# A change to a kernel

A Trainium2 kernel in raw Bass. Each change is traced through the code before it is run; then its result is given, and at the end why.

## The inputs

From the reference program:

~~~python
D_MODEL = 1024
BATCH = 1
SEQ = 256
DEPTH = 2
CTX_LEN = 256
GRID_W = 64
N_DIR = 2
N_BRANCH = 3
BRANCH_WIDTH = 512
RMS_EPS = 1e-6
NEG_INF = -1e30
RWKV_HEAD = 64
RWKV_HEADS = BRANCH_WIDTH // RWKV_HEAD
RWKV_DECAY_LORA = 64
RWKV_A_LORA = 64
RWKV_V_LORA = 32
RWKV_G_LORA = 128
RWKV_LNX_EPS = 64e-5
NA_HEAD = 64
NA_HEADS = BRANCH_WIDTH // NA_HEAD
NA_WIN_R = 8
NA_WIN_C = 16
NA_QC = 16
NA_BAND = NA_QC + NA_WIN_C
NA_NCB = GRID_W // NA_QC
MLSTM_HEADS = 4
MLSTM_DQK = 64
MLSTM_DV = BRANCH_WIDTH // MLSTM_HEADS
MLSTM_CHUNK = 64
GATE_CAP = 15.0
ROPE_ROT = MLSTM_DQK // 4
ROPE_BASE = 10000.0
N_EXPERTS = 64
TOP_K = 8
N_GROUPS = 8
TOPK_GROUPS = 4
D_EXPERT = 128
D_SHARED = 256
ROUTED_SCALE = 2.5
RWKV_COLS = 3 * BRANCH_WIDTH + N_DIR * RWKV_DECAY_LORA + N_DIR * RWKV_A_LORA + RWKV_G_LORA
NA_COLS = 3 * BRANCH_WIDTH
MLSTM_QK = MLSTM_HEADS * MLSTM_DQK
MLSTM_COLS = 2 * MLSTM_QK + 2 * BRANCH_WIDTH + 2 * N_DIR * MLSTM_HEADS
GATE_COLS = N_BRANCH * D_MODEL
~~~

The reference program's inputs, by name, type and shape:

~~~text
x: float32 [1, 256, 1024]
c: float32 [1, 1024]
ctx: float32 [1, 256, 1024]
c_ctx: float32 [1024]
w_ada: float32 [2, 1024, 6144]
b_ada: float32 [2, 6144]
norm1_g: float32 [2, 1024]
norm2_g: float32 [2, 1024]
w_in: float32 [2, 1024, 8080]
rw_mu: float32 [2, 1920]
rw_w0: float32 [2, 2, 512]
rw_w2: float32 [2, 2, 64, 512]
rw_a0: float32 [2, 2, 512]
rw_a2: float32 [2, 2, 64, 512]
rw_k_k: float32 [2, 512]
rw_k_a: float32 [2, 512]
rw_r_k: float32 [2, 8, 64]
rw_g2: float32 [2, 128, 512]
rw_lnx_g: float32 [2, 512]
rw_lnx_b: float32 [2, 512]
rw_v0: float32 [1, 512]
rw_v1: float32 [1, 512, 32]
rw_v2: float32 [1, 32, 512]
na_qn_g: float32 [2, 64]
na_kn_g: float32 [2, 64]
na_rpb: float32 [2, 8, 15, 31]
ml_i_bias: float32 [2, 2, 4]
ml_f_bias: float32 [2, 2, 4]
ml_norm_g: float32 [2, 512]
w_branch: float32 [2, 3, 512, 1024]
w_out: float32 [2, 1024, 1024]
moe_router: float32 [2, 1024, 64]
moe_bias: float32 [2, 64]
moe_w_gate: float32 [2, 64, 1024, 128]
moe_w_up: float32 [2, 64, 1024, 128]
moe_w_down: float32 [2, 64, 128, 1024]
sh_w_gate: float32 [2, 1024, 256]
sh_w_up: float32 [2, 1024, 256]
sh_w_down: float32 [2, 256, 1024]
~~~

## The kernel

This version passes the check below. Parts that the changes do not touch are left out, as marked.

~~~python
from contextlib import ExitStack
import numpy as np
import concourse.bass as bass
from concourse import mybir
F32 = mybir.dt.float32
U32 = mybir.dt.uint32
ALU = mybir.AluOpType
ACT = mybir.ActivationFunctionType
AX = mybir.AxisListType
P = 128
D = 1024
KD = D // P
SEQ = 256
CTX = 256
T = CTX + SEQ
DEPTH = 2
C = 512
KC = C // P
GRID_W = 64
HD = 64
HEADS = C // HD
L = 64
# ... lines 23 to 26 left out
E_ROUTED = 64
# ... lines 28 to 43 left out
DECAY = float(np.exp(-0.5))
LEVELS = (1, 2, 4, 8, 16, 32)
R_T, K_T, V_T, WD_T, AD_T, GD_T, GATE_T = 0, 4, 8, 12, 13, 14, 15
NQ_T, NK_T, MQ_T, MK_T, MO_T = 0, 4, 8, 10, 12
PAR = {}
def _par_layout():
    at = 0
# ... lines 51 to 59 left out
    at = 0
# ... lines 61 to 69 left out
def constants():
    c = np.zeros((P, NCST), np.float32)
    def put(name, a):
        at, n = CST[name]
# ... lines 74 to 76 left out
    half = np.arange(P) // HD
# ... lines 78 to 82 left out
    inv = (np.float32(10000.0) ** (-np.arange(16, dtype=np.float32) / np.float32(16))).astype(np.float32)
# ... lines 84 to 116 left out
class Signal:
    def __init__(self, sem, base=0):
        self.sem = sem
        self.base = base
    def at(self, n):
        return self.base + n
    def advance(self, n):
        self.base += n
# ... lines 125 to 142 left out
    def cst(self, name, rows=P):
        at, n = CST[name]
        return self.cst_sb[0:rows, at:at + n]
    def par(self, l, name, rows=P):
        at, n = PAR[name]
# ... lines 148 to 153 left out
    at, g = {2: (1, "n1"), 3: (1, "n1"), 8: (4, "n2"), 9: (4, "n2")}[b]
    for s in range(2):
        last = dve.scalar_tensor_tensor(
            out=k.mod[:, l, s, b * 4:(b + 1) * 4], in0=k.mod[:, l, s, b * 4:(b + 1) * 4], scalar=1.0,
            in1=k.par(l, g)[:, b * 4 - at * KD:(b + 1) * 4 - at * KD], op0=ALU.add, op1=ALU.mult)
# ... lines 159 to 176 left out
        last = pe.matmul(out, k.gate_ring[:, v % k.slots, c], h[:, c], start=c == 0, stop=c == KD - 1)
# ... lines 178 to 190 left out
def stage_start(nc, k, x, h, pr):
# ... lines 192 to 197 left out
    with ExitStack() as ctx:
# ... lines 199 to 205 left out
        ps = ctx.enter_context(nc.psum_tensor("mod_ps", [P, 2, 512], F32))
# ... lines 207 to 209 left out
        with nc.Block(no_gpsimd_drain=True) as block:
# ... lines 211 to 222 left out
            def _(act):
# ... lines 224 to 230 left out
                for j in range(ADA_FIRST):
# ... lines 232 to 234 left out
                    act.activation(row[:, j % 2], ps[:, j % 2, 0:P], ACT.Copy).then_inc(row_out.sem, 1)
# ... lines 236 to 241 left out
            def _(pe):
# ... lines 243 to 249 left out
                def turn(j):
                    pe.wait_ge(row_out.sem, row_out.at(j + 1))
                    pe.transpose(psT[:, j, 0:P], row[:, j % 2], k.cst("ident")).then_inc(turned.sem, 1)
# ... lines 253 to 263 left out
            def _(dve):
                dve.memset(ps[:], 0.0).then_inc(zeroed.sem, 1)
# ... lines 266 to 272 left out
                for b in range(ADA_FIRST):
                    dve.wait_ge(turned.sem, turned.at(b + 1))
# ... lines 275 to 292 left out
        def sb(name, shape):
            return ctx.enter_context(nc.sbuf_tensor(f"rt_{name}{l}", shape, F32))
# ... lines 295 to 301 left out
        self.bank = self.psT[:].rearrange("p s (q c) n -> p (s q) (c n)", q=2)
# ... lines 303 to 307 left out
def stage_norm(nc, k, l, x, h, t0, rt, xg, more_xg, sw):
# ... lines 309 to 314 left out
    M = len(segments) * E_ROUTED
    psScore, psBias = rt.bank[:, 1, 0:N], rt.bank[:, 0, 0:1]
    BY_DVE = 2
    with ExitStack() as ctx:
# ... lines 319 to 322 left out
        ps = ctx.enter_context(nc.psum_tensor(f"norm_ps{l}", [P, 512], F32))
# ... lines 324 to 329 left out
        with nc.Block(no_gpsimd_drain=True) as block:
            @block.sync
            def _(sp):
# ... lines 333 to 336 left out
                sp.dma_start(xg[:, 1:], xg[:, 0:1].broadcast_to([P, ROWS_AHEAD[l] - 3, D])).then_inc(k.cleared.sem, 16)
                sp.dma_start(more_xg, xg[:, 0:1].broadcast_to([P, 2, D])).then_inc(k.cleared.sem, 16)
            @block.scalar
            def _(act):
# ... lines 341 to 346 left out
                act.activation(rstd[:, t0:T], rstd[:, t0:T], ACT.Exp, scale=-0.5).then_inc(root_done.sem, 1)
# ... lines 348 to 416 left out
def stage_projection(nc, k, l, h, pr, pn, vna, vml):
    NBLK, NB = 10, 6
# ... lines 419 to 427 left out
    with ExitStack() as ctx:
        ps = ctx.enter_context(nc.psum_tensor(f"win_ps{l}", [P, NB, 512], F32))
        psA = ctx.enter_context(nc.psum_tensor(f"win_psA{l}", [P, 512], F32))
# ... lines 431 to 436 left out
        with nc.Block(no_gpsimd_drain=True) as block:
# ... lines 438 to 457 left out
            def _(pe):
# ... lines 459 to 469 left out
                def turn(a):
# ... lines 471 to 473 left out
                    pe.transpose(psT[:, 0:P], row[:, a % 2], k.cst("ident")).then_inc(ada_turned.sem, 1)
# ... lines 475 to 499 left out
            def _(act):
                def row_out(a):
# ... lines 502 to 504 left out
                    act.activation(row[:, a % 2], psA[:, 0:P], ACT.Copy).then_inc(ada_out.sem, 1)
                for n in range(4 * NBLK):
                    act.wait_ge(tile_done.sem, tile_done.at(n + 1))
                    if n < 36:
                        dst = (pr if n < 16 else pn if n < 32 else vna)[:, n % (16 if n < 32 else 4), first(n):T]
                        act.activation(dst, ps[:, n % NB, first(n):T], ACT.Copy).then_inc(tile_out.sem, 1)
                    else:
                        act.activation(vml[:, n % 4, :, 0:P], ps[:, n % NB].rearrange("p (h v) -> p h v", h=ML_HEADS),
                                       ACT.Copy).then_inc(tile_out.sem, 1)
# ... lines 514 to 518 left out
            def _(dve):
# ... lines 520 to 522 left out
                if NA:
# ... lines 524 to 526 left out
                    dve.memset(psA[:], 0.0).then_inc(zeroed.sem, 1)
# ... lines 528 to 581 left out
def stage_projection_by_seven(nc, k, l, h, pr, pn, vna, vml):
    NBLK, NB = 10, 8
# ... lines 584 to 599 left out
    first_of, pair_of, ends, bank = [], [], [], 0
# ... lines 601 to 610 left out
    with ExitStack() as ctx:
        def sb(name, shape):
            return ctx.enter_context(nc.sbuf_tensor(f"win_{name}{l}", shape, F32))
        ps = ctx.enter_context(nc.psum_tensor(f"win_ps{l}", [P, NB, 512], F32))
# ... lines 615 to 643 left out
        with nc.Block(no_gpsimd_drain=True) as block:
# ... lines 645 to 683 left out
            def _(act):
                for u, (pair, j, m) in enumerate(units):
                    q, n = first_of[u], 4 * j + m
                    act.wait_ge(done.sem, done.at(q + 1))
                    if pair:
                        if pair_of[u] >= 2:
                            act.wait_ge(taken.sem, taken.at(pair_of[u] - 1))
                        act.activation(p1[:, pair_of[u] % 2], ps[:, q % NB, 0:256], ACT.Copy).then_inc(act_out.sem, 1)
# ... lines 692 to 754 left out
def stage_attention(nc, k, l, pn, vna, h1):
# ... lines 756 to 758 left out
    NU = len(units)
# ... lines 760 to 770 left out
    with ExitStack() as ctx:
        def sb(name, shape):
            return ctx.enter_context(nc.sbuf_tensor(f"na_{name}{l}", shape, F32))
# ... lines 774 to 790 left out
        if NF:
            psG = ctx.enter_context(nc.psum_tensor(f"na_psG{l}", [P, T - c0], F32))
# ... lines 793 to 795 left out
        with nc.Block(no_gpsimd_drain=True) as block:
# ... lines 797 to 811 left out
            def _(act):
                for i in range(NP):
                    act.activation(ksq[:, i], pn[:, NK_T + i], ACT.Square).then_inc(sq_done.sem, 1)
# ... lines 815 to 821 left out
                for i in range(NP):
                    act.wait_ge(logged.sem, logged.at(i + 1))
                    act.activation(rk[:, i], rk[:, i], ACT.Exp, scale=-0.5).then_inc(rk_done.sem, 1)
                act.wait_ge(logged.sem, logged.at(NP + 1))
                act.activation(rq[:, qt0:4], rq[:, qt0:4], ACT.Exp, scale=-0.5).then_inc(rq_done.sem, 1)
# ... lines 827 to 832 left out
                def turned_out(v):
                    for e in range(2):
# ... lines 835 to 838 left out
                        act.activation(pt[:, e, 0:n], psT[:, e, 0:n], ACT.Copy).then_inc(pt_out.sem, 1)
# ... lines 840 to 859 left out
            def _(dve):
# ... lines 861 to 873 left out
                def scores_out(v):
# ... lines 875 to 878 left out
                    for e in range(2):
                        bank, scale = 2 * (v % 2) + e, rq[:, qt, 2 * hp + e:2 * hp + e + 1]
# ... lines 881 to 981 left out
def stage_mlstm(nc, k, l, pr, pn, vml, h1):
# ... lines 983 to 993 left out
    with ExitStack() as ctx:
        def sb(name, shape):
            return ctx.enter_context(nc.sbuf_tensor(f"ml_{name}{l}", shape, F32))
# ... lines 997 to 1020 left out
        psA = pp("psA", [P, 3, 512])
# ... lines 1022 to 1041 left out
        with nc.Block(no_gpsimd_drain=True) as block:
# ... lines 1043 to 1061 left out
            def _(act):
# ... lines 1063 to 1086 left out
                for u, (h, d) in enumerate(units):
# ... lines 1088 to 1100 left out
                    act.activation(bs[:, d, c0:T], psB[:, c0:T], ACT.Copy).then_inc(bs_done.sem, 1)
# ... lines 1102 to 1125 left out
            def _(dve):
# ... lines 1127 to 1153 left out
                def argue(u):
                    h, d = units[u]
                    dve.wait_ge(bs_done.sem, bs_done.at(u + 1))
                    dve.tensor_tensor(arg[:, d, c0:T].rearrange("p (j n) -> p j n", n=P),
                                      bs[:, d, c0:T].rearrange("p (j n) -> p j n", n=P),
                                      tri[:, d].unsqueeze(1).broadcast_to([P, NQ, P]), ALU.add).then_inc(arg_done.sem, 1)
# ... lines 1160 to 1212 left out
            def _(pe):
# ... lines 1214 to 1226 left out
                for i in range(6):
                    src = g[:, i * P:(i + 1) * P] if i < 4 else gc[:, (i - 4) * P:(i - 3) * P]
# ... lines 1229 to 1286 left out
def stage_rwkv_features(nc, k, l, pr, pn, sg, aa, kk, ka, g, h):
# ... lines 1288 to 1299 left out
    NT = len(order)
# ... lines 1301 to 1311 left out
    with ExitStack() as ctx:
        def sb(name, shape):
            return ctx.enter_context(nc.sbuf_tensor(f"rf_{name}{l}", shape, F32))
# ... lines 1315 to 1327 left out
        ps = ctx.enter_context(nc.psum_tensor(f"rf_ps{l}", [P, 4, 512], F32))
        psK = ctx.enter_context(nc.psum_tensor(f"rf_psK{l}", [P, 2, 512], F32))
        psG = ctx.enter_context(nc.psum_tensor(f"rf_psG{l}", [P, 2, 512], F32))
# ... lines 1331 to 1337 left out
        with nc.Block(no_gpsimd_drain=True) as block:
            @block.sync
            def _(sp):
# ... lines 1341 to 1346 left out
                else:
                    sp.wait_ge(shifted.sem, shifted.at(VS + KC))
                    sp.dma_start(k.d_vf, pr[:, V_T:V_T + KC]).then_inc(vf_moved.sem, 16)
# ... lines 1350 to 1359 left out
            def _(act):
# ... lines 1361 to 1403 left out
                for c in range(KC):
                    act.wait_ge(klogged.sem, klogged.at(c + 1))
                    act.activation(sq[:, c], sq[:, c], ACT.Exp, scale=-0.5).then_inc(kroot_done.sem, 1)
# ... lines 1407 to 1415 left out
            def _(dve):
# ... lines 1417 to 1445 left out
                def sums(n):
# ... lines 1447 to 1497 left out
            def _(pe):
# ... lines 1499 to 1512 left out
                for n, (kind, d, c) in enumerate(jobs):
# ... lines 1514 to 1523 left out
                    if kind in "wa":
                        src, wt = (pr[:, WD_T], w2) if kind == "w" else (pr[:, AD_T], a2)
# ... lines 1526 to 1530 left out
                    elif kind == "v1":
                        pe.wait_ge(shifted.sem, shifted.at(VS + KC))
                        for i in range(KC):
                            last = pe.matmul(ps[0:32, n % 4], v1[:, i], pr[:, V_T + i], start=i == 0, stop=i == KC - 1)
# ... lines 1535 to 1540 left out
        for x, n in zip((w_in, mix_done, sum_done, own_done, shifted, act_done, lora_done, lora_out, vf_moved, kk_raw,
                         ksq_done, ksum_done, kclamped, klogged, kroot_done, kk_done, ka_done, saved),
                        (16, 1, NT, NT, NT, 2, len(jobs), G, 16, KC, KC, KC, KC, KC, KC, KC, KC, 32)):
            x.advance(n)
        end_ahead(k, NF)
# ... lines 1546 to 1552 stand in the diff
    NCH = SEQ // L
    NST = T // L
    NV = T // P
    late = l == DEPTH - 1
    outs = range(NCH if late else 0, NST)
    with ExitStack() as ctx:
        def sb(name, shape):
            return [ctx.enter_context(nc.sbuf_tensor(f"sc_{name}{l}{d}", shape, F32)) for d in range(2)]
# ... lines 1561 to 1567 stand in the diff
        room = h[:].rearrange("p c t -> p (c t)").rearrange("p (b d o c n) -> p b d o c n", b=2, d=2, o=2, c=KC)
# ... lines 1569 to 1589 stand in the diff
        psS = [half(d, 2, 1) for d in range(2)]
        psY = [half(d, 3, 0) for d in range(2)]
        def chunk(d, n):
            seg, i = n // NCH, n % NCH
            return seg * NCH + (i if d == 0 else NCH - 1 - i)
        def columns(d, n):
            return slice(chunk(d, n) * L, (chunk(d, n) + 1) * L)
        def w(eng, d, name, n, count=1):
            s = sem[d][name]
            eng.wait_ge(s.sem, s.at(count + (n - (outs.start if name == "rows" else 0)) * per_step[name]))
        def y_read(n):
            return 1 + len(range(outs.start, max(n, outs.start)))
        eye = k.cst("eye").unsqueeze(1).broadcast_to([P, KC, L])
        with nc.Block(no_gpsimd_drain=True) as block:
            @block.scalar
            def _(act):
                def exponentials(d, n):
                    if n:
# ... lines 1608 to 1634 stand in the diff
                def step(n):
                    for m in range(1, 5):
                        for d in range(2):
                            copied(d, n, m)
# ... lines 1639 to 1643 left out
                                token_major(d, n)
                    if n + 2 < NST:
                        exponentials(0, n + 2)
                    for d in range(2):
# ... lines 1648 to 1654 stand in the diff
                        if n in outs:
                            w(act, d, "rows", n)
                            act.activation(y[:, d, :, chunk(d, n), 0:L], psY[d], ACT.Copy
                                           ).then_inc(sem[d]["yout"].sem, 1)
                        if n + 1 < NST:
# ... lines 1660 to 1662 left out
                for j in range(NV):
                    values(j)
                for d in range(2):
                    copied(d, 0, 0)
                for n in range(NST):
                    step(n)
                act.wait_ge(bonus_done.sem, bonus_done.at(1))
            def operands(eng, d, n):
                col = columns(d, n)
                w(eng, d, "exps", n)
                eng.tensor_tensor(bb[d][:], kk[:, :, col], aa[:, d, :, col], ALU.mult)
                eng.tensor_tensor(kd[d][:], ka[:, :, col], aa[:, d, :, col], ALU.mult)
                eng.drain()
                eng.tensor_tensor(kd[d][:], kd[d][:], pr[:, K_T:K_T + KC, col], ALU.add)
# ... lines 1677 to 1684 stand in the diff
                for b in range(2):
# ... lines 1686 to 1696 stand in the diff
                    f = j // NCH * NCH + max(j % NCH, NCH - 1 - j % NCH)
                    for d in range(2):
                        w(pool, d, "queries", f)
                    col = slice(j * L, (j + 1) * L)
# ... lines 1701 to 1709 left out
                    pool.tensor_tensor(both, both, k.par(l, "rk").unsqueeze(2).broadcast_to([P, KC, L]), ALU.mult)
                    pool.drain()
                    pool.tensor_tensor(kk[:, :, col], both, pr[:, R_T:R_T + KC, col], ALU.mult)
# ... lines 1713 to 1722 left out
            def _(dve):
                for d in range(2):
                    dve.memset(S[d][:], 0.0).then_inc(sem[d]["state"].sem, 1)
                    dve.memset(k.scratch[:, d:d + 1], 0.0).then_inc(sem[d]["yout"].sem, 1)
                dve.drain()
                def level_mask(d, m):
                    lev = k.cst(f"lev{d}").rearrange("p (m n) -> p m n", m=6)[:, m]
# ... lines 1730 to 1743 stand in the diff
                def inverse(d, n):
                    w(dve, d, "nn", n, 6)
                    dve.tensor_tensor(NT[d][:].rearrange("p (b c) n -> p b c n", b=2), psI[d],
                                      eye.rearrange("p (b c) n -> p b c n", b=2), ALU.add).then_inc(sem[d]["inv"].sem, 1)
                def masks(d, n):
                    if n < 2:
                        dve.wait_ge(filled.sem, filled.at(n + 1))
                    w(dve, d, "mats", n)
                    kept = k.cst(f"mra{d}").unsqueeze(1).broadcast_to([P, KC, P]).bitcast(U32)
                    for o in range(2):
                        last = dve.copy_predicated(M[n % 2][d][:, o], kept, psA[d][:, o])
                    last.then_inc(sem[d]["masked"].sem, 1)
                def add_products(d, n):
                    w(dve, d, "s", n)
                    dve.tensor_tensor(S2[d][:], S[d][:], psS[d], ALU.add)
# ... lines 1759 to 1765 stand in the diff
                        for d in range(2):
                            factor(d, n, m + 1)
                        if n + 1 < NST:
                            (rows_query if m % 2 else key_query)((m - 1) // 2, n + 1)
# ... lines 1770 to 1786 stand in the diff
                    operands(dve, d, 0)
                dve.wait_ge(filled.sem, filled.at(1))
                for d in range(2):
                    first_factor(d, 0)
                    masks(d, 0)
                for d in range(2):
                    factor(d, 0, 1)
                for n in range(NST):
                    step(n)
            @block.tensor
            def _(pe):
                heads = [(h, h // 2, (h % 2) * HD) for h in range(HEADS)]
                def values(j):
# ... lines 1800 to 1806 stand in the diff
                    w(pe, d, "feats", n)
                    if n:
# ... lines 1809 to 1820 stand in the diff
                    w(pe, d, "xi", n, m + 1)
                    if m:
                        w(pe, d, "wtout", n, m)
                    else:
                        w(pe, d, "masked", n)
# ... lines 1826 to 1835 stand in the diff
                            pe.matmul(psW[d][to:to + HD, hp], wt, x, start=True, stop=True)
                    def backward(hp, out):
                        for r in (0, HD):
                            to, wt, x = operands_of(hp, r)
                            last = pe.matmul(out[to:to + HD], x, wt, start=True, stop=True)
                        return last
                    if m < 5:
# ... lines 1843 to 1851 stand in the diff
                    else:
                        for hp in range(KC // 2):
                            for b in range(2):
                                last = backward(hp + b * KC // 2, psI[d][:, b, hp])
                    last.then_inc(sem[d]["nn"].sem, 1)
                def between(d, n, m):
# ... lines 1858 to 1860 left out
                    elif m == 1:
                        w(pe, d, "state", n)
                        pe.wait_ge(sem[d]["yout"].sem, sem[d]["yout"].at(y_read(n)))
                        for h, hp, r in heads:
# ... lines 1865 to 1905 stand in the diff
                def rows_of_state(d, n):
                    if n in outs:
                        for h, hp, r in heads:
                            last = pe.matmul(psY[d][r:r + HD, hp], S[d][r:r + HD, hp], ra[n % 2][d][r:r + HD, hp, 0],
                                             start=False, stop=hp == KC - 1)
                        last.then_inc(sem[d]["rows"].sem, 1)
                def step(n):
# ... lines 1913 to 1921 stand in the diff
                        rows_of_chunk(d, n)
                    for d in range(2):
                        if n + 1 < NST:
# ... lines 1925 to 1936 stand in the diff
                    step(n)
        for d in range(2):
            for n in names:
                if n == "yout":
# ... lines 1941 to 1948 stand in the diff
        filled.advance(2)
def stage_rwkv_readout(nc, k, l, pr, bonus, g, y, h, late_gates):
    (y_sum, mean_ps, cen, sq_done, var_ps, logged, root_done, bon_ps, bon_out, scaled, affine, out_done, h_in) = k.signals(
        "ro_ysum", "ro_mean", "ro_centred", "ro_sq", "ro_var", "ro_log", "ro_root", "ro_bonus", "ro_bonus_out", "ro_scaled",
# ... lines 1953 to 1955 left out
    def rows(d, c):
        return y[:, d, c, t0 // L:T // L, 0:L]
    def blocks(t):
        return t.rearrange("p (n l) -> p n l", l=L)
    with ExitStack() as ctx:
        def sb(name, n):
            return ctx.enter_context(nc.sbuf_tensor(f"ro_{name}{l}", [P, n, N], F32))
# ... lines 1963 to 1966 left out
        psV = ctx.enter_context(nc.psum_tensor(f"ro_psV{l}", [P, KC, 512], F32))
        psB = ctx.enter_context(nc.psum_tensor(f"ro_psB{l}", [P, 2, 512], F32))
        with nc.Block(no_gpsimd_drain=True) as block:
# ... lines 1970 to 1975 left out
            def _(dve):
# ... lines 1977 to 1982 left out
                for c in range(KC):
                    dve.wait_ge(bon_ps.sem, bon_ps.at(c + 1))
                    dve.tensor_tensor(t1[:, c], psB[:, c % 2, 0:N], pr[:, V_T + c, t0:T], ALU.mult).then_inc(bon_out.sem, 1)
# ... lines 1986 to 1996 left out
            def _(act):
# ... lines 1998 to 2004 left out
                for c in range(KC):
                    act.wait_ge(logged.sem, logged.at(c + 1))
                    act.activation(root[:, c], root[:, c], ACT.Exp, scale=-0.5).then_inc(root_done.sem, 1)
# ... lines 2008 to 2014 left out
            def _(pe):
# ... lines 2016 to 2028 left out
                for c in range(KC):
                    pe.wait_ge(sq_done.sem, sq_done.at(c + 1))
                    pe.matmul(psV[:, c, 0:N], k.cst("blk"), sq[:, c], start=True, stop=True).then_inc(var_ps.sem, 1)
# ... lines 2032 to 2041 left out
def stage_merge(nc, k, l, pr, pn, x, h, late_gates, t0, x_source):
# ... lines 2043 to 2047 left out
    NG, NB = 3 * KD, 3 * KC
# ... lines 2049 to 2052 left out
    with ExitStack() as ctx:
# ... lines 2054 to 2058 left out
        psG = ctx.enter_context(nc.psum_tensor(f"mg_psG{l}", [P, 3, 512], F32))
        psY = ctx.enter_context(nc.psum_tensor(f"mg_psY{l}", [P, 3, 512], F32))
# ... lines 2061 to 2174 left out
def stage_moe(nc, k, l, x, t0, gj, ring, h, rt, xg, more_y):
# ... lines 2176 to 2178 left out
    NH, NP, NU, UNITS = expert_units(l)
# ... lines 2180 to 2190 left out
    (table, ht_late, rows_clear, waited, turned, xt_out, xg_done, xs_done, xa_done, flipped, flip_out, y_done, out0, out1, next_list,
     next_ps, next_out) = k.signals("xp_table", "ht_late", "xp_clear", "xp_waited", "xp_turned", "xp_xt", "xp_gu", "xp_sig", "xp_act", "xp_flip",
                          "xp_flip_out", "xp_y", "xp_out0", "xp_out1", "xp_next", "xp_next_ps", "xp_next_out", fresh=True)
    with ExitStack() as ctx:
        def sb(name, shape, dt=F32):
            return ctx.enter_context(nc.sbuf_tensor(f"rt_{name}{l}", shape, dt))
# ... lines 2197 to 2203 left out
        tok = sb("tok", [P, NU], U32)
# ... lines 2205 to 2242 left out
        psT, bank = rt.psT, rt.bank
        psG = ctx.enter_context(nc.psum_tensor(f"xp_psG{l}", [P, 2, 512], F32))
        psY = ctx.enter_context(nc.psum_tensor(f"xp_psY{l}", [P, 2, 512], F32))
# ... lines 2246 to 2253 left out
        psU = (psG, psY)
# ... lines 2255 to 2273 left out
        with nc.Block(no_gpsimd_drain=True) as block:
# ... lines 2275 to 2301 left out
            def _(pool):
                pool.memset(k.scratch[:, 0:1], 0.0).then_inc(y_done.sem, NU)
                pool.memset(k.scratch[:, 1:2], 0.0).then_inc(turned.sem, AHEAD)
# ... lines 2305 to 2317 left out
                def gather(r, u):
                    pool.wait_ge(turned.sem, rows_free(r, u))
# ... lines 2320 to 2348 left out
            def _(pe):
                for tt in range(NTT):
                    half = rt.halves[tt * P // CTX]
# ... lines 2352 to 2421 left out
                with pe.Fori(0, R) as r:
                    def turn(u):
# ... lines 2424 to 2428 left out
                        last.then_inc(turned.sem, 1)
# ... lines 2430 to 2443 left out
                    def flip(u):
# ... lines 2445 to 2447 left out
                        pe.transpose(psG[:, u % 2, 2 * P:3 * P], a[:, u % 2], k.cst("ident")).then_inc(flipped.sem, 1)
# ... lines 2449 to 2477 left out
            def _(act):
# ... lines 2479 to 2482 left out
                for tt in range(NTT):
                    for q in range(2):
# ... lines 2485 to 2487 left out
                        act.activation(ht[:, tt % 2, q * 4:q * 4 + 4], psH[:, q], ACT.Copy).then_inc(ht_out.sem, 1)
                for j in range(2):
                    act.wait_ge(gu_done.sem, gu_done.at(j + 1))
                    act.activation(sgs[:, j, 0:N], psU[j][:, 0, 0:N], ACT.Sigmoid).then_inc(sig_done.sem, 1)
                act.wait_ge(order_out.sem, order_out.at(1))
                R = loops(act)
                with act.Fori(0, R) as r:
                    def tokens_out(u):
                        act.wait_ge(turned.sem, n_at(r, u) + AHEAD + 1)
# ... lines 2497 to 2505 left out
                    def rows_out(u):
                        act.wait_ge(y_done.sem, n_at(r, u) + NU + 1)
                        act.wait_ge(stored[u % OUT].sem, out_free(r, u))
                        act.activation(y_rows[u % OUT][:, 0:512], psY[:, 0], ACT.Copy).then_inc(out0.sem, 1)
# ... lines 2510 to 2519 left out
            def _(dve):
# ... lines 2521 to 2585 left out
                dve.tensor_scalar(dg[:], k.cst("ident", NE)[:, 0:NE], key[0:NE], None, ALU.mult).then_inc(keyed.sem, 1)
# ... lines 2587 to 2626 left out
                dve.tensor_scalar(tok[:], dst[:], 3, None, ALU.logical_shift_right).then_inc(table.sem, 1)
# ... lines 2628 to 2663 left out
                with dve.Fori(0, R) as r:
# ... lines 2665 to 2704 left out
                    dve.tensor_scalar(tok[:], nxt[:], 3, None, ALU.logical_shift_right).then_inc(table.sem, 1)
# ... lines 2706 to 2710 left out
def stage_combine(nc, k, l, x, t0, gj, h=None, pr=None):
# ... lines 2712 to 2720 left out
    diag_done, summed, mixed, turned, x_done, out_done = k.signals(
# ... lines 2722 to 2727 left out
    with ExitStack() as ctx:
# ... lines 2729 to 2740 left out
        ps = ctx.enter_context(nc.psum_tensor(f"cb_ps{l}", [P, 2, KD, P], F32))
        d_y = k.d_y.rearrange("(t p g j) n -> t g p j n", p=P, g=NG, j=PER)
        with nc.Block(no_gpsimd_drain=True) as block:
# ... lines 2744 to 2763 left out
            if norm:
                @block.scalar
                def _(act):
# ... lines 2767 to 2775 left out
                    def modulate(tt, end):
                        act.wait_ge(scaled.sem, scaled.at(tt + 1))
                        s = tt * P // CTX
                        for c in range(end):
                            last = act.activation(h[:, c, tt * P:(tt + 1) * P], tmp[:, tt % 2, c], ACT.Identity,
                                                  scale=k.mod[:, l + 1, s, KD + c:KD + c + 1],
# ... lines 2782 to 2794 left out
            def _(dve):
# ... lines 2796 to 2811 left out
                def residual(tt):
                    dve.wait_ge(turned.sem, turned.at(tt + 1))
# ... lines 2814 to 2823 left out
                        dve.tensor_scalar(diag[:, tt * NP + i], k.cst("ident"), gj[:, n:n + 1], None, ALU.mult
                                          ).then_inc(diag_done.sem, 1)
                for tt in range(NTT):
                    for i, j in enumerate(BY_DVE):
# ... lines 2828 to 2831 left out
                        if i == 0:
                            if tt >= 2:
                                dve.wait_ge(turned.sem, turned.at(tt - 1))
# ... lines 2835 to 2854 left out
            def _(pe):
# ... lines 2856 to 2862 left out
                for tt in range(NTT):
# ... lines 2864 to 2877 left out
                    last.then_inc(turned.sem, 1)
# ... lines 2879 to 2890 left out
def hybrid_backbone_kernel(nc, d):
# ... lines 2892 to 2901 left out
    with ExitStack() as top:
# ... lines 2903 to 2913 left out
        pn = keep("pn", [P, 16, T])
        x = pn[:, NK_T:NK_T + KD]
        gj = [keep(f"gj{l}", [P, (T if l < DEPTH - 1 else CTX) // P * TOP_K]) for l in range(DEPTH)]
        for l in range(DEPTH):
            t0 = 0 if l < DEPTH - 1 else CTX
            with ExitStack() as lay:
                pr = lay.enter_context(nc.sbuf_tensor(f"pr{l}", [P, 16, T], F32))
# ... lines 2921 to 2969 left out
def layout(i):
# ... lines 2971 to 2974 left out
    def wt(w, cols=None):
# ... lines 2976 to 3047 left out
~~~

## The check

Each version is built for the chip and then run in the instruction-level simulator with its race detector on. The run must end, and the outputs must be finite and agree with the reference within bounds. A version can fail by a data race, a semaphore race, a deadlock, NaN or inf, wrong values, a read of memory that it has not written, or a refusal by the build. The simulator fills memory that was never written with NaN and refuses most reads of bytes that still belong to an earlier tile.

## Change 1, to the kernel above

~~~diff
--- before.py
+++ after.py
@@ -1546,7 +1546,7 @@
 def stage_rwkv_scan(nc, k, l, pr, pn, sg, aa, kk, ka, y, h):
     names = ("exps", "feats", "queries", "mats", "turned", "masked", "tok", "xi", "across", "nn", "wtout", "inv", "r",
              "rout", "u", "uout", "s", "rows", "yout", "state")
-    per_step = dict(exps=1, feats=1, queries=1, mats=1, turned=1, masked=1, tok=1, xi=6, across=5, nn=6, wtout=5, inv=1,
+    per_step = dict(exps=1, feats=1, queries=1, mats=1, turned=1, masked=1, tok=1, xi=6, across=4, nn=6, wtout=5, inv=1,
                     r=1, rout=1, u=1, uout=1, s=1, rows=1, yout=1, state=1)
     sem = [dict(zip(names, k.signals(*[f"scan{d}_{n}" for n in names]))) for d in range(2)]
     bonus_done, values_ps, values_out, filled = k.signals("scan_bonus", "scan_values_ps", "scan_values_out", "scan_filled")
@@ -1561,7 +1561,8 @@
         bb = sb("bb", [P, KC, L])
         kd = sb("kd", [P, KC, L])
         S2 = sb("S2", [P, KC, L])
-        ex = sb("ex", [P, 3, KC, L])
+        rise = sb("rise", [P, KC, L])
+        fall = [sb(f"fall{b}", [P, KC, L + 1]) for b in range(3)]
         ra = [sb("ra", [P, KC, 2, L]),
               [pn[:, NK_T + d].rearrange("p (c a n) -> p c a n", c=KC, a=2) for d in range(2)]]
         hat = [sb(f"hat{b}", [P, KC, 2, L]) for b in range(2)]
@@ -1569,21 +1570,20 @@
         M = [[room[:, b, d] for d in range(2)] for b in range(2)]
         NT = sb("NT", [P, KC, L])
         XI = sb("XI", [P, KC, L])
-        X0 = ctx.enter_context(nc.sbuf_tensor(f"sc_X0{l}", [P, 2, KC, L], F32))
+        X0 = [pn[0:HD, NK_T + 2 + d].rearrange("p (h n) -> p h n", h=HEADS) for d in range(2)]
         bk = sb("bk", [P, HEADS, L])
         uv = ctx.enter_context(nc.sbuf_tensor(f"sc_uv{l}", [P, NST, HEADS, L], F32))
         rhs = sb("rhsb", [P, KC, L])
         S = sb("S", [P, KC, L])
-        wl = [sb(f"wl{b}", [P, KC]) for b in range(3)]
         ps = [ctx.enter_context(nc.psum_tensor(f"sc_ps{l}{d}", [P, 4, 512], F32)) for d in range(2)]
         def half(d, bank, i):
             return ps[d][:, bank, i * 256:(i + 1) * 256].rearrange("p (c n) -> p c n", c=KC)
         psA = [ps[d][:, 0:2].rearrange("p b (h n) -> p b h n", n=P) for d in range(2)]
         psW = [half(d, 0, 0) for d in range(2)]
         psWT = [half(d, 1, 0) for d in range(2)]
-        psA2 = [half(d, 3, 1) for d in range(2)]
-        psV = [ps[d][:, 2].rearrange("p (c n) -> p c n", c=KC) for d in range(2)]
-        psBK = [[half(d, 2, o) for o in range(2)] for d in range(2)]
+        psA2 = [[half(d, 3 - o, 1)[0:HD] for o in range(2)] for d in range(2)]
+        psV = [ps[d][:, 2] for d in range(2)]
+        psBK = [ps[d][:, 2] for d in range(2)]
         psI = [ps[d][:, 0:2, 0:2 * L].rearrange("p b (c n) -> p b c n", c=KC // 2) for d in range(2)]
         psR = [half(d, 3, 0) for d in range(2)]
         psU = [half(d, 2, 0) for d in range(2)]
@@ -1608,27 +1608,21 @@
                         w(act, d, "feats", n - 1)
                         w(act, d, "queries", n - 1)
                     sums = sg[:, d, :, chunk(d, n)]
-                    incl, excl, total = sums[:, :, 1 - d:1 - d + L], sums[:, :, d:d + L], sums[:, :, L - d * L]
-                    act.activation(ex[d][:, 2], incl, ACT.Exp, scale=DECAY)
-                    act.activation(ex[d][:, 0], incl, ACT.Exp, scale=-DECAY)
-                    act.activation(ex[d][:, 1], excl, ACT.Exp, scale=-DECAY)
-                    act.activation(wl[n % 3][d][:], total, ACT.Exp, scale=-DECAY).then_inc(sem[d]["exps"].sem, 1)
+                    act.activation(rise[d][:], sums[:, :, 1 - d:1 - d + L], ACT.Exp, scale=DECAY)
+                    act.activation(fall[n % 3][d][:], sums, ACT.Exp, scale=-DECAY).then_inc(sem[d]["exps"].sem, 1)
                 def values(j):
                     act.wait_ge(values_ps.sem, values_ps.at(j + 1))
                     src = psV[j % 2]
                     for i, r in ((0, 0), (1, HD)):
                         at = uv[:, 2 * j + i]
-                        act.activation(at[HD:P, 0:HEADS:2], src[r:r + HD, :, 0:HD], ACT.Copy)
-                        last = act.activation(at[0:HD, 1:HEADS:2], src[r:r + HD, :, HD:P], ACT.Copy)
+                        last = act.activation(at[HD:P].rearrange("p h n -> p (h n)"), src[r:r + HD], ACT.Copy)
                     last.then_inc(values_out.sem, 1)
                 def copied(d, n, m):
                     w(act, d, "nn", n, m + 1)
                     act.activation(NT[d][:], psWT[d], ACT.Copy).then_inc(sem[d]["wtout"].sem, 1)
                 def token_major(d, n):
                     w(act, d, "turned", n)
-                    for o in range(2):
-                        last = act.activation(bk[d][:, o:HEADS:2], psBK[d][o], ACT.Copy)
-                    last.then_inc(sem[d]["tok"].sem, 1)
+                    act.activation(bk[d][:].rearrange("p h n -> p (h n)"), psBK[d], ACT.Copy).then_inc(sem[d]["tok"].sem, 1)
                 def right_side(d, n):
                     w(act, d, "r", n)
                     act.activation(rhs[d][:], psR[d], ACT.Copy, scale=0.5).then_inc(sem[d]["rout"].sem, 1)
@@ -1648,7 +1642,7 @@
                         at = uv[:, chunk(d, n)]
                         w(act, d, "u", n)
                         act.activation(at[0:HD, 0:HEADS:2], psU[d][0:HD], ACT.Copy)
-                        act.activation(at[HD:P, 1:HEADS:2], psU[d][HD:P], ACT.Copy).then_inc(sem[d]["uout"].sem, 1)
+                        act.activation(at[0:HD, 1:HEADS:2], psU[d][HD:P], ACT.Copy).then_inc(sem[d]["uout"].sem, 1)
                     if n + 2 < NST:
                         exponentials(1, n + 2)
                     for d in range(2):
@@ -1677,8 +1671,8 @@
                 eng.drain()
                 if n > 1:
                     w(eng, d, "turned", n - 2)
-                eng.tensor_tensor(hat[n % 2][d][:, :, 0], bb[d][:], ex[d][:, 2], ALU.mult)
-                eng.tensor_tensor(hat[n % 2][d][:, :, 1], kd[d][:], ex[d][:, 2], ALU.mult
+                eng.tensor_tensor(hat[n % 2][d][:, :, 0], bb[d][:], rise[d][:], ALU.mult)
+                eng.tensor_tensor(hat[n % 2][d][:, :, 1], kd[d][:], rise[d][:], ALU.mult
                                   ).then_inc(sem[d]["feats"].sem, 1)
             @block.gpsimd
             def _(pool):
@@ -1686,11 +1680,11 @@
                     pool.memset(room[:, b], 0.0)
                     if b == 0:
                         for d in range(2):
-                            pool.tensor_copy(X0[:, d], eye)
+                            pool.tensor_copy(X0[d], k.cst("eye", HD).unsqueeze(1).broadcast_to([HD, HEADS, L]))
                     pool.drain()
-                    for o, r in ((0, 0), (1, HD)):
+                    for o in range(2):
                         for d in range(2):
-                            pool.tensor_copy(room[r:r + HD, b, d, o, :, L:P], eye[r:r + HD])
+                            pool.tensor_copy(room[0:HD, b, d, o, :, L:P], eye[0:HD])
                     pool.drain()
                     pool.memset(k.scratch[:, 2 + b:3 + b], 0.0).then_inc(filled.sem, 1)
                 def bonus(j):
@@ -1730,14 +1724,17 @@
                     return lev.unsqueeze(1).broadcast_to([P, KC, L])
                 def rows_query(d, n):
                     w(dve, d, "exps", n)
-                    dve.tensor_tensor(ra[n % 2][d][:, :, 0], pr[:, R_T:R_T + KC, columns(d, n)], ex[d][:, 0], ALU.mult)
+                    dve.tensor_tensor(ra[n % 2][d][:, :, 0], pr[:, R_T:R_T + KC, columns(d, n)], fall[n % 3][d][:, :, 1 - d:1 - d + L],
+                                      ALU.mult)
                 def key_query(d, n):
                     dve.scalar_tensor_tensor(out=ra[n % 2][d][:, :, 1], in0=kk[:, :, columns(d, n)], scalar=-1.0,
-                                             in1=ex[d][:, 1], op0=ALU.mult, op1=ALU.mult
+                                             in1=fall[n % 3][d][:, :, d:d + L], op0=ALU.mult, op1=ALU.mult
                                              ).then_inc(sem[d]["queries"].sem, 1)
                 def first_factor(d, n):
                     w(dve, d, "mats", n)
-                    dve.copy_predicated(X0[:, d], level_mask(d, 0).bitcast(U32), psA2[d]).then_inc(sem[d]["xi"].sem, 1)
+                    for o in range(2):
+                        last = dve.copy_predicated(X0[d][:, o:HEADS:2], level_mask(d, 0)[0:HD].bitcast(U32), psA2[d][o])
+                    last.then_inc(sem[d]["xi"].sem, 1)
                 def factor(d, n, m):
                     w(dve, d, "nn", n, m)
                     dve.tensor_tensor(XI[d][:], psW[d], level_mask(d, m), ALU.mult).then_inc(sem[d]["xi"].sem, 1)
@@ -1759,7 +1756,7 @@
                 def decay(d, n):
                     if n in outs:
                         w(dve, d, "rows", n)
-                    dve.tensor_tensor(S[d][:], S2[d][:], wl[n % 3][d][:].unsqueeze(2).broadcast_to([P, KC, L]),
+                    dve.tensor_tensor(S[d][:], S2[d][:], fall[n % 3][d][:, :, L - d * L].unsqueeze(2).broadcast_to([P, KC, L]),
                                       ALU.mult).then_inc(sem[d]["state"].sem, 1)
                 def step(n):
                     for m in range(1, 5):
@@ -1770,17 +1767,18 @@
                     for d in range(2):
                         inverse(d, n)
                     if n + 1 < NST:
+                        first_factor(0, n + 1)
+                        masks(0, n + 1)
+                        first_factor(1, n + 1)
+                        masks(1, n + 1)
+                    if n + 1 < NST:
                         for d in range(2):
-                            first_factor(d, n + 1)
-                            masks(d, n + 1)
-                    for d in range(2):
-                        add_products(d, n)
-                    dve.drain()
-                    for d in range(2):
-                        decay(d, n)
-                        if n + 1 < NST:
+                            add_products(d, n)
+                        dve.drain()
+                        for d in range(2):
+                            decay(d, n)
                             factor(d, n + 1, 1)
-                    dve.drain()
+                        dve.drain()
                 for d in range(2):
                     rows_query(d, 0)
                     key_query(d, 0)
@@ -1800,7 +1798,7 @@
                     if j >= 2:
                         pe.wait_ge(values_out.sem, values_out.at(j - 1))
                     for hp in range(KC):
-                        last = pe.transpose(psV[j % 2][:, hp], pr[:, V_T + hp, j * P:(j + 1) * P], k.cst("ident"))
+                        last = pe.transpose(psV[j % 2][:, hp * P:(hp + 1) * P], pr[:, V_T + hp, j * P:(j + 1) * P], k.cst("ident"))
                     last.then_inc(values_ps.sem, 1)
                 def matrices(d, n):
                     w(pe, d, "queries", n)
@@ -1809,12 +1807,12 @@
                         w(pe, d, "inv", n - 1)
                         w(pe, d, "rout", n - 1)
                     for h, hp, r in heads:
-                        o = h % 2
-                        for a, q in enumerate((r, HD - r)):
-                            pe.matmul(psA[d][q:q + HD, o, hp], hat[n % 2][d][r:r + HD, hp, a],
-                                      ra[n % 2][d][r:r + HD, hp].rearrange("p a n -> p (a n)"), start=True, stop=True)
+                        pe.matmul(psA[d][:, h % 2, hp], hat[n % 2][d][r:r + HD, hp].rearrange("p a n -> p (a n)"),
+                                  ra[n % 2][d][r:r + HD, hp].rearrange("p a n -> p (a n)"), start=True, stop=True)
+                    if n:
+                        w(pe, d, "tok", n - 1)
                     for h, hp, r in heads:
-                        last = pe.matmul(psA2[d][r:r + HD, hp], ra[n % 2][d][r:r + HD, hp, 1], hat[n % 2][d][r:r + HD, hp, 0],
+                        last = pe.matmul(psA2[d][h % 2][:, hp], ra[n % 2][d][r:r + HD, hp, 1], hat[n % 2][d][r:r + HD, hp, 0],
                                          start=True, stop=True)
                     last.then_inc(sem[d]["mats"].sem, 1)
                 def level(d, n, m):
@@ -1826,10 +1824,10 @@
                     def place(hp, r, m):
                         return HD - r if hp >= KC // 2 and m % 2 else r
                     def operands_of(hp, r):
+                        if m == 0:
+                            return place(hp, r, 1), M[n % 2][d][0:HD, r // HD, hp, L:P], X0[d][:, 2 * hp + r // HD]
                         at = place(hp, r, m)
-                        wt = M[n % 2][d][at:at + HD, r // HD, hp, L:P] if m == 0 else NT[d][at:at + HD, hp]
-                        x = X0[at:at + HD, d, hp] if m == 0 else XI[d][at:at + HD, hp]
-                        return place(hp, r, m + 1), wt, x
+                        return place(hp, r, m + 1), NT[d][at:at + HD, hp], XI[d][at:at + HD, hp]
                     def forward(hp):
                         for r in (0, HD):
                             to, wt, x = operands_of(hp, r)
@@ -1843,9 +1841,11 @@
                         for hp in range(KC // 2):
                             forward(hp)
                             last = backward(hp + KC // 2, psWT[d][:, hp + KC // 2])
-                        last.then_inc(sem[d]["across"].sem, 1)
+                        if m:
+                            last.then_inc(sem[d]["across"].sem, 1)
                         between(d, n, m)
-                        w(pe, d, "across", n, m + 1)
+                        if m:
+                            w(pe, d, "across", n, m)
                         for hp in range(KC // 2):
                             forward(hp + KC // 2)
                             last = backward(hp, psWT[d][:, hp])
@@ -1865,41 +1865,35 @@
                             pe.matmul(psR[d][r:r + HD, hp], ra[n % 2][d][r:r + HD, hp, 1], S[d][r:r + HD, hp],
                                       start=hp == 0, stop=False)
                     elif m == 2:
-                        if n == 0:
-                            pe.wait_ge(values_out.sem, values_out.at(NV))
                         for h, hp, r in heads:
-                            q = HD - r
-                            last = pe.matmul(psR[d][r:r + HD, hp], M[n % 2][d][q:q + HD, h % 2, hp, L:P],
-                                             uv[q:q + HD, chunk(d, n), h], start=False, stop=hp == KC - 1)
+                            last = pe.matmul(psR[d][r:r + HD, hp], M[n % 2][d][HD:P, h % 2, hp, L:P],
+                                             uv[HD:P, chunk(d, n), h], start=False, stop=hp == KC - 1)
                         last.then_inc(sem[d]["r"].sem, 1)
                     elif m == 3:
-                        if d:
-                            w(pe, 0, "nn", n, m + 1)
                         for hp in range(KC):
-                            for o, e in ((0, d), (1, 1 - d)):
-                                r = o * HD
-                                for a, q in enumerate((r, HD - r)):
-                                    last = pe.matmul(psBK[e][o][q:q + HD, hp], hat[n % 2][e][r:r + HD, hp, a],
-                                                     k.cst("ident")[r:r + HD, r:r + HD], start=True, stop=True)
-                                if d and hp == KC - 1:
-                                    last.then_inc(sem[e]["turned"].sem, 1)
+                            last = pe.transpose(psBK[d][:, hp * P:(hp + 1) * P],
+                                                hat[n % 2][d][:, hp].rearrange("p a n -> p (a n)"), k.cst("ident"))
+                        last.then_inc(sem[d]["turned"].sem, 1)
                 def corrections(d, n):
                     w(pe, d, "rout", n)
                     w(pe, d, "inv", n)
-                    w(pe, d, "tok", n)
+                    if n + 1 < NST:
+                        w(pe, d, "xi", n + 1)
+                    else:
+                        w(pe, d, "tok", n)
                     for h, hp, r in heads:
                         last = pe.matmul(psU[d][r:r + HD, hp], NT[d][r:r + HD, hp], rhs[d][r:r + HD, hp],
                                          start=True, stop=True)
                     last.then_inc(sem[d]["u"].sem, 1)
                 def state_product(d, n):
                     w(pe, d, "uout", n)
+                    if n + 1 == NST:
+                        return
                     for h, hp, r in heads:
                         last = pe.matmul(psS[d][r:r + HD, hp], bk[d][:, h], uv[:, chunk(d, n), h], start=True, stop=True)
                     last.then_inc(sem[d]["s"].sem, 1)
                 def rows_of_chunk(d, n):
                     if n in outs:
-                        if n + 1 < NST:
-                            w(pe, d, "xi", n + 1)
                         for h, hp, r in heads:
                             pe.matmul(psY[d][r:r + HD, hp], uv[:, chunk(d, n), h], M[n % 2][d][:, h % 2, hp, 0:L],
                                       start=hp == 0, stop=False)
@@ -1913,9 +1907,10 @@
                     for m in range(1, 6):
                         for d in range(2):
                             level(d, n, m)
+                    if n + 1 < NST:
+                        for d in range(2):
+                            matrices(d, n + 1)
                     for d in range(2):
-                        if n + 1 < NST:
-                            matrices(d, n + 1)
                         corrections(d, n)
                     for d in range(2):
                         state_product(d, n)
@@ -1925,12 +1920,11 @@
                             level(d, n + 1, 0)
                         else:
                             rows_of_state(d, n)
-                values(0)
-                values(1)
+                for j in range(NV):
+                    values(j)
+                pe.wait_ge(values_out.sem, values_out.at(NV))
                 for d in range(2):
                     matrices(d, 0)
-                values(2)
-                values(3)
                 for d in range(2):
                     level(d, 0, 0)
                 for n in range(NST):
@@ -1941,8 +1935,10 @@
                     sem[d][n].advance(y_read(NST))
                 elif n == "rows":
                     sem[d][n].advance(len(outs))
+                elif n == "s":
+                    sem[d][n].advance(NST - 1)
                 else:
-                    sem[d][n].advance(per_step[n] * NST + (n == "state"))
+                    sem[d][n].advance(per_step[n] * NST)
         bonus_done.advance(1)
         values_ps.advance(NV)
         values_out.advance(NV)
~~~

### Trace

1. The hunks in order.
   - Names: `across` drops from 5 to 4 per step.
   - Buffers: `ex` and `wl` become `rise` and `fall[3]`; `X0` moves to `pn[0:HD, NK_T+2+d]`.
   - PSUM views: `psA2` splits over banks 3 and 2 (second halves); `psV` and `psBK` are whole bank 2.
   - ACT: two exponentials, `values` into `at[HD:P]`, one-copy `token_major`, U always into `at[0:HD]`.
   - DVE and Pool: `rise`/`fall` reads, eyes in rows 0:HD, `first_factor` in two copies, last `add_products`/`decay` skipped.
   - PE: joined `matrices`, `level` 0 from rows 0:HD without `across`, transposes at m == 3, waits moved to `corrections`, values first, last state product skipped.
   - End: `s` advances `NST - 1`, `state` advances `NST`.

2. Space. Old bytes per partition: ex 2·3072, X0 2048, wl 96, total 8288. New: rise 2·1024, fall 6·4·65·4 = 6240, total 8288. No growth.

3. Does `fall` have the right shape and columns? The old slices of `sums` were 0:64 and 1:65, with total at 64 or 0, so all 65 entries were already read. d=0: incl 1:65, excl 0:64, total 64. d=1: incl 0:64, excl 1:65, total 0. `1 - d`, `d` and `L - d * L` match.

4. Can ACT overwrite `fall` early? At step n it writes slot (n+2)%3, last used by `decay(n-1)`. ACT has first taken `copied(d, n, 4)`, behind `nn` of step n. PE issued those after `w(pe, d, "state", n)`, value 1+n, which is memset plus n decays, so `decay(n-1)` is finished. For n=0 slot 2 is fresh. `rise` is one buffer; `exponentials(n)` waits for feats n-1, its only readers. Both close.

5. X0 in `pn`: one tile has 512 columns, 8 heads × 64. `ra[1]` uses NK_T+0 and +1, X0 uses +2 and +3, so they are disjoint. Pool fills X0 and drains before `filled`; DVE waits `filled.at(1)` before `first_factor(d, 0)`. Whether another stage holds +2 and +3 live here is in left-out lines; the printed scan shows no other reader. `first_factor(n+1)` waits `mats` n+1, later in PE order than `level(n, 0)`'s reads; the Trainium skill's TensorE page states that matmuls complete in program order.

6. Layout. `matrices` yields M=128 rows: a=0 (b) in 0:64, a=1 (k) in 64:128, for both head parities. The mask was already shared by both parities, which had opposite placements, so its row halves must serve either operand. Eyes are in `room[0:HD,...,L:P]`, the b-by-key block. `uv` has U in 0:64, V in 64:128. The transpose of `hat[:, hp]` gives rows (a n) and columns hp·128 + o·64, so `bk[:, 2hp+o]` matches `(h n)`. `psR` takes `M[HD:P]` with `uv[HD:P]`, k rows with V. `psU[HD:P]` copied into `at[0:HD, 1::2]` places odd U correctly. Values: src rows 0:64 and 64:128 are chunks 2j and 2j+1, 512 columns by head. The algebra agrees.

7. Is removing `across` at m=0 safe? The PSUM page warns that two row tiles writing one bank × quadrant collide. For m=0 every weight and moving operand starts at partition 0, so one row tile writes psW and psWT. Column places remain `place(hp, r, 1)`, what level 1 expects. For m=1..4 the waits are `across` 4n+m, with exactly four increments per step. Level 1 starts after `xi` and `wtout`, hence after nn of level 0. No collision.

8. Row tiles in `matrices`: even heads use row 0 and banks 0 and 3; odd heads use row 64 and banks 1 and 2. The next `level` 0 writes bank 1 from row 0 only after `masked`. Clean.

9. Bank 2 through a step n: `psBK` at m == 3. Are psS and psU of n-1 read? `state` n at m == 1 covers psS, and `uout` n-1 was waited for in `state_product`. ACT reads psBK, `tok` n. `matrices(n+1)` waits `w(pe, d, "tok", n - 1)` with its own n, so tok of step n, before psA2[1]. DVE reads psA2[1], then `xi` value 6(n+1)+1; `corrections` waits for that before psU. psS follows `uout`. At the last step `corrections` waits `tok` itself. Every handover is ordered.

10. Bank 3: psR is read by ACT before `rout`, waited for in `matrices` ahead of psA2[0]. The previous psY read is covered by `yout` at m == 1. `rows_of_chunk` lost its xi wait, but `corrections(d, n)` precedes it with the same wait. In the last step there is no new psA2 and `rout` is waited. m == 1 and m == 2 into psR use different row tiles (0 and 64, then 64 only); the second begins after level 2's `xi`/`wtout`, which follow the nn increment issued after m == 1's products. Closed.

11. Start: PE runs values 0..3; j=2 and 3 wait for out 1 and 2, then `values_out.at(NV)`, before psA2[1] touches bank 2. ACT's values need only PE. Any earlier exponentials need at most queries and feats of chunk 0 from DVE, which do not wait on PE. This covers the removed wait at m == 2.

12. Could PE's new xi wait cycle? In step n PE issues level 5, then both `matrices`, then waits xi. DVE needs nn 6 for both inverses, then mats 0, `first_factor(0)`, `masks(0)`, mats 1: all issued earlier. `tok` in `matrices` needs ACT after turned at m == 3, also earlier. No cycle. The removed cross-direction `nn` wait belonged to transposes of both directions issued together; each direction now writes its own bank with full-height operands.

13. Counts: s is incremented 7 times for NST=8 and advanced by 7. state has 1 memset + 7 decays = 8, advanced 8; its last wait (n=7) asks 8. across is 32. xi keeps 6 per step. The dropped last decay feeds nothing, since `rows_of_state(7)` reads S from decay 6.

14. Legality: `copy_predicated` has output, mask and PSUM source all [64,4,64] starting at partition 0. Pool touches SBUF only. Transposes write fp32 128-column slices in one bank.

15. Forecast: the riskiest new access is psA2[1] in bank 2 beside psBK and psU. `w(pe, d, "tok", n - 1)` closes one side and `w(pe, d, "xi", n + 1)` the other. No fault was found; residual risk is the hidden life of the two `pn` tiles. The version should pass.

Verdict before the run: it passes the check (chance of passing: 86 in 100).

### Result

The version passed the check. It also gave the right result on a Trainium2 chip.

## Why change 1 passed

A near version failed with a data race:

~~~text
PsumBankConflict: PSUM bank conflict (core 0): PE WRITE(sc_ps01) and the earlier Activation READ(sc_ps01) both use PSUM bank 6, partitions 0-31, and nothing orders them: the earlier instruction is Activation instruction #355 and engine PE is only synchronized with Activation instructions through #354.
Prior Instruction I-3731 : ACT Activation wait:S[na_pv_turned_58]>=57 out=[dt.float32@sc_bk01_set:[[512, 128], [1, 512]]] in=[dt.float32@sc_ps01_set+1024:[[2048, 128], [1, 512]], 0, 1, 0] func=ActivationFunctionType.Copy  update:S[scan1_tok_130]++1
[cut]
~~~

From that version to this one:

~~~diff
--- before.py
+++ after.py
@@ -1810,4 +1810,6 @@
                         pe.matmul(psA[d][:, h % 2, hp], hat[n % 2][d][r:r + HD, hp].rearrange("p a n -> p (a n)"),
                                   ra[n % 2][d][r:r + HD, hp].rearrange("p a n -> p (a n)"), start=True, stop=True)
+                    if n:
+                        w(pe, d, "tok", n - 1)
                     for h, hp, r in heads:
                         last = pe.matmul(psA2[d][h % 2][:, hp], ra[n % 2][d][r:r + HD, hp, 1], hat[n % 2][d][r:r + HD, hp, 0],
@@ -1876,7 +1878,8 @@
                     w(pe, d, "rout", n)
                     w(pe, d, "inv", n)
-                    w(pe, d, "tok", n)
                     if n + 1 < NST:
                         w(pe, d, "xi", n + 1)
+                    else:
+                        w(pe, d, "tok", n)
                     for h, hp, r in heads:
                         last = pe.matmul(psU[d][r:r + HD, hp], NT[d][r:r + HD, hp], rhs[d][r:r + HD, hp],
~~~

The place most easily broken is PSUM bank 2 of each direction. `psBK[d]` fills the whole bank at m == 3. The new `psA2[1]` is `half(d, 2, 1)[0:HD]`, in the same bank. ACT empties `psBK` in `token_major` and only then raises `tok`. PE issues `matrices(d, n + 1)` before `corrections(d, n)`, so a wait in `corrections` comes too late; this version puts it inside `matrices`: `w(pe, d, "tok", n - 1)`. Called with n + 1, it waits for the `tok` of step n.

The near version waited for `tok` only in `corrections`, after those matmuls. Its message names an ACT read of `sc_ps01_set+1024`, copied to `sc_bk01_set`: element 1024 is two banks of 512, so bank 2 of `ps[1]`, which the message calls bank 6. The update is `scan1_tok_130`. PE was ordered only through ACT #354, while the read is #355. The PE write is likely the odd heads' `psA2` matmul; the message does not print it.

The deciding rule, from the message and the PSUM page, is that two engines must not be unordered on one bank and 32-partition quadrant. The second hunk keeps the rest ordered: `xi` of n + 1 follows DVE's read of `psA2` and, through `mats`, implies `tok`; the last step, without new matrices, waits for `tok` itself. The chip run of this version was right; the near version on a chip is not run.

The trace in hindsight. The forecast was right. Step 9 decided it: it followed bank 2 from `psBK` through `tok` to `psA2[1]`, then through `xi` to `psU`, and treated the last step apart. That is the handover which the near version broke. Recounted: 8288 bytes before and after, `across` at 4n+m with 32 in all, `xi` at 6(n+1)+1, seven `s` increments, and one memset plus seven decays making 8 for `state`. Step 5 rested on left-out lines for the life of the two `pn` tiles; the pass settles that doubt for the checked run, as far as the race detector and values can show. Step 12's missing cycle is confirmed, since the run ended.

To carry over. When a PSUM view moves into a bank that another engine still reads, place the wait on that reader's semaphore before the first write to the bank. A wait in a later function on the same queue does not cover matmuls issued ahead of it.
